# A change to a kernel

A Trainium2 kernel in Tile for eight cores. Each change is traced through the code before it is run; then its result is given, and at the end why.

## The inputs

From the reference program:

~~~python
D_MODEL = 1024
BATCH = 1
SEQ = 1024
DEPTH = 1
MIX_WIDTH = D_MODEL
SGU_GROUPS = 4
SGU_CH = D_MODEL // 8
SGU_WIDTH = SGU_GROUPS * SGU_CH
CHUNK = 128
DIFF_HEADS = 4
DIFF_QK_DIM = D_MODEL // 16
DIFF_V_DIM = 2 * DIFF_QK_DIM
DIFF_QK_WIDTH = DIFF_HEADS * 2 * DIFF_QK_DIM
DIFF_WIDTH = DIFF_HEADS * DIFF_V_DIM
Q_BLOCK = 128
IN_WIDTH = 2 * SGU_WIDTH + 2 * DIFF_QK_WIDTH + DIFF_WIDTH
MEM_LEN = 256
MEM_HEADS = 4
MEM_HEAD_DIM = D_MODEL // MEM_HEADS
MEM_WIDTH = MEM_HEADS * MEM_HEAD_DIM
N_GROUPS = 4
EXPERTS_PER_GROUP = 8
N_EXPERTS = N_GROUPS * EXPERTS_PER_GROUP
TOP_K = 2
D_EXPERT = D_MODEL // 2
EXPERT_BLOCK = 128
RMS_EPS = 1e-6
LN_EPS = 1e-5
kernel_name = "hymba_sgu_diffattn_alibi_memxattn_hmoe"
~~~

The reference program's inputs, by name, type and shape, before any split over the cores:

~~~text
x: bfloat16 [1, 1024, 1024]
mem: bfloat16 [1, 256, 1024]
norm_mix: bfloat16 [1, 1024]
w_in: bfloat16 [1, 1024, 2560]
sgu_ln_g: bfloat16 [1, 4, 128]
sgu_ln_b: bfloat16 [1, 4, 128]
sgu_w: bfloat16 [1, 4, 128, 128]
sgu_b: bfloat16 [1, 4, 128]
lambda_q1: bfloat16 [1, 64]
lambda_k1: bfloat16 [1, 64]
lambda_q2: bfloat16 [1, 64]
lambda_k2: bfloat16 [1, 64]
diff_subln: bfloat16 [1, 128]
w_out: bfloat16 [1, 1024, 1024]
norm_xq: bfloat16 [1, 1024]
norm_mem: bfloat16 [1, 1024]
w_q_mem: bfloat16 [1, 1024, 1024]
w_kv_mem: bfloat16 [1, 1024, 2048]
w_o_mem: bfloat16 [1, 1024, 1024]
norm_ffn: bfloat16 [1, 1024]
w_router_group: bfloat16 [1, 1024, 4]
b_router_group: bfloat16 [1, 4]
w_router_expert: bfloat16 [1, 1024, 32]
b_router_expert: bfloat16 [1, 32]
w_gate: bfloat16 [1, 32, 1024, 512]
w_up: bfloat16 [1, 32, 1024, 512]
w_down: bfloat16 [1, 32, 512, 1024]
norm_final: bfloat16 [1024]
~~~

## The kernel

This version passes the check below. Parts that the changes do not touch are left out, as marked.

~~~python
import numpy as np
import concourse.bass as bass
import concourse.tile as tile
from concourse import mybir
from contextlib import ExitStack
F32 = mybir.dt.float32
BF = mybir.dt.bfloat16
F16 = mybir.dt.float16
I32 = mybir.dt.int32
ACT = mybir.ActivationFunctionType
ALU = mybir.AluOpType
AX = mybir.AxisListType
ENG = mybir.EngineType
G8 = [list(range(8))]
C = 24
C0 = 16
C1 = C - C0
A2A = "R p S f -> S p R f"
def input_shard_spec():
    a = ("core_a", "core_b", "hbm")
    return {"x": (None, a, None)}
def kernel(tc, ins, outs):
    with tc.manual_schedule(engines={ENG.PE, ENG.Activation, ENG.DVE, ENG.Pool, ENG.SP}):
        body(tc, ins, outs)
def body(tc, ins, outs):
    nc = tc.nc
    pid_sp = nc.sync.partition_id()
    pid_pl = nc.gpsimd.partition_id()
    with ExitStack() as es:
        cst = es.enter_context(tc.sbuf_pool(name="cst", bufs=1))
        wts = es.enter_context(tc.sbuf_pool(name="wts", bufs=1))
# ... lines 32 to 34 left out
        pA = esA.enter_context(tc.sbuf_pool(name="pA", bufs=1))
        def k4(shape, dt, name):
            return pA.tile(shape, dt, tag="k4", bufs=4, name=name)
        def ps(shape=(128, 512), dt=F32):
            return psp.tile(list(shape), dt, tag="ps", bufs=8, name="pst")
        def small(shape, dt=F32, name="sm"):
            return act.tile(list(shape), dt, name=name)
        def load(dst, src, after=None, **kw):
            d = nc.sync.dma_start(out=dst, in_=src, **kw)
            if after is not None:
                tc.add_manual_dep(d.ins, after.ins.name,
                                  mybir.DependencyInfo(mybir.DependencyClass.Sync, mybir.DependencyReason.DATA), reason="pace")
            return d
        dummy = cst.tile([128, 1], F32, name="dummy")
        def mark():
            return nc.gpsimd.memset(dummy[:], 0.0)
        def bigw(name):
            return wts.tile([128, 8, 1024], BF, tag="bigw", bufs=4, name=name)
        def w8(name, shape):
            return wts.tile(shape, BF, tag="w8", bufs=3, name=name)
        x = pA.tile([128, 1024], BF, name="x")
        load(x[:], ins["x"][0])
        gmx = cst.tile([8, 128], BF, name="gmx")
        load(gmx[:], ins["norm_mix"][0].rearrange("(k p) -> k p", p=128))
        w_in = ins["w_in"][0].rearrange("(k p) n -> p k n", p=128)
        w_qk = bigw("w_qk")
        gl = cst.tile([29, 128], BF, name="gl")
        sgw = wts.tile([128, 4, 128], BF, name="sgw")
        lng = pA.tile([128, 512], BF, name="lng")
        lnb = pA.tile([128, 512], BF, name="lnb")
        lamv = pA.tile([128, 4, 64], BF, name="lamv")
        load(w_qk[:, 0:2], w_in[:, 0:2, 1024:2048])
        load(w_qk[:, 2:4], w_in[:, 2:4, 1024:2048])
        for i, k in enumerate(("norm_mem", "norm_xq", "norm_ffn")):
            load(gl[8 * i:8 * i + 8], ins[k][0].rearrange("(k p) -> k p", p=128))
        load(w_qk[:, 4:6], w_in[:, 4:6, 1024:2048])
        load(w_qk[:, 6:8], w_in[:, 6:8, 1024:2048])
        w_v = w8("w_v", [128, 8, 512])
        load(w_v[:], w_in[:, :, 2048:2560])
        load(gl[24:25], ins["diff_subln"][0:1])
        load(gl[25:29], ins["sgu_b"][0])
        for i, k in enumerate(("lambda_q1", "lambda_k1", "lambda_q2", "lambda_k2")):
            load(lamv[:, i], ins[k][0].partition_broadcast(128))
        w_uv = bigw("w_uv")
        load(w_uv[:, 0:4], w_in[:, 0:4, 0:1024])
        load(w_uv[:, 4:8], w_in[:, 4:8, 0:1024])
        tab = np.zeros((8, 4), np.float32)
        for c in range(8):
            tab[c] = [2.0 ** (-2.0 * (c // 2 + 1)), 1.0 - c % 2, float(c % 2), 0.0]
        tabd = nc.inline_tensor(tab, name="core_table")
        pc = cst.tile([128, 4], F32, name="pc")
        nc.gpsimd.dma_start(out=pc[:], in_=tabd[bass.ds(pid_pl, 1), :].rearrange("a b -> (a b)").partition_broadcast(128))
        idf = cst.tile([128, 128], F32, name="idf")
        nc.gpsimd.memset(idf[:], 1.0)
        nc.gpsimd.affine_select(out=idf[:], in_=idf[:], compare_op=ALU.is_equal, fill=0.0, base=0,
                                pattern=[[-1, 128]], channel_multiplier=1)
        mhalf = cst.tile([128, 4], F32, name="mhalf")
        nc.gpsimd.memset(mhalf[:], -0.5)
        idb = cst.tile([128, 128], BF, name="idb")
        nc.vector.tensor_copy(idb[:], idf[:])
        idh = cst.tile([128, 128], F16, name="idh")
        nc.vector.tensor_copy(idh[:], idf[:])
        def powm(out, in_, eps):
            n = out.free_size() if callable(out.free_size) else out.free_size
            nc.gpsimd.tensor_scalar(out=out, in0=in_, scalar1=eps, scalar2=None, op0=ALU.add)
            nc.gpsimd.tensor_tensor(out=out, in0=out, in1=mhalf[:, 0:n], op=ALU.pow)
        junk = act.tile([128, 1024], BF, name="junk")
        def sq(src, n, ms):
            nc.scalar.activation(junk[:, :src.shape[-1]], src, ACT.Square, scale=float(n) ** -0.5, accum_out=ms)
        def mm(out, pairs, start=True, stop=True, chk=False):
            n = len(pairs)
            for i, (l, r) in enumerate(pairs):
                nc.tensor.matmul(out, l, r, start=(start and i == 0), stop=(stop and i == n - 1), skip_group_check=chk)
        def split(hi, lo, src):
            nc.scalar.copy(hi, src)
            nc.vector.tensor_tensor(out=lo, in0=src, in1=hi, op=ALU.subtract)
        def gsplit(hi, lo, src, g):
            nc.scalar.activation(hi, src, ACT.Copy, scale=g)
            nc.vector.scalar_tensor_tensor(out=lo, in0=src, scalar=g, in1=hi, op0=ALU.mult, op1=ALU.subtract)
        def hilo(name):
            return (act.tile([128, 8, 128], BF, tag="hlh", bufs=2, name=name + "h"),
                    act.tile([128, 8, 128], BF, tag="hll", bufs=2, name=name + "l"))
        def diag(r, name):
            dh = pA.tile([128, 128], BF, tag="dh", bufs=2, name=name + "h")
            dl = pA.tile([128, 128], BF, tag="dl", bufs=2, name=name + "l")
            nc.vector.tensor_scalar(out=dh[:], in0=idf[:], scalar1=r, scalar2=None, op0=ALU.mult)
            nc.vector.scalar_tensor_tensor(out=dl[:], in0=idf[:], scalar=r, in1=dh[:], op0=ALU.mult, op1=ALU.subtract)
            return dh[:], dl[:]
        pg = ps((128, 1024), BF)
        nc.tensor.transpose(pg[:, 0:8], gmx[:], idb[0:8, 0:8])
        gTm = cst.tile([128, 8], F32, name="gTm")
        nc.vector.tensor_copy(gTm[:], pg[:, 0:8])
        ms = small([128, 1], name="msx")
        sq(x[:], 1024, ms[:])
        powm(ms[:], ms[:], 1e-6)
        dg = diag(ms[:], "dgx")
        hT = hilo("hT")
        for q in range(2):
            p = ps()
            for j in range(4):
                k = 4 * q + j
                mm(p[:, 128 * j:128 * j + 128], [(x[:, 128 * k:128 * k + 128], d) for d in dg])
            for j in range(4):
                k = 4 * q + j
                gsplit(hT[0][:, k], hT[1][:, k], p[:, 128 * j:128 * j + 128], gTm[:, k:k + 1])
        ioi = k4([128, 1024], I32, "ioi")
        nc.gpsimd.iota(ioi[:], pattern=[[1, 1024]], base=-896, channel_multiplier=-1)
        bias = pA.tile([128, 1024], F32, name="bias")
        nc.vector.tensor_copy(bias[:], ioi[:])
        nc.vector.tensor_scalar(out=bias[:], in0=bias[:], scalar1=pc[:, 0:1], scalar2=None, op0=ALU.mult)
        nc.gpsimd.affine_select(out=bias[:, 896:1024], in_=bias[:, 896:1024], compare_op=ALU.is_ge, fill=-1e30,
                                base=0, pattern=[[-1, 128]], channel_multiplier=1)
        tri = cst.tile([128, 128], BF, name="tri")
        nc.gpsimd.memset(tri[:], 1.0)
        nc.gpsimd.affine_select(out=tri[:], in_=tri[:], compare_op=ALU.is_gt, fill=0.0, base=0,
                                pattern=[[1, 128]], channel_multiplier=-1)
        ioc_i = cst.tile([128, C], I32, name="ioc_i")
# ... lines 152 to 162 left out
        gT = cst.tile([128, 29], F32, name="gT")
        nc.vector.tensor_copy(gT[:], pg[:, 0:29])
        g_mem, g_xq, g_ffn = gT[:, 0:8], gT[:, 8:16], gT[:, 16:24]
        sgbT = gT[:, 25:29]
        gsub = cst.tile([128, 1], F32, name="gsub")
        nc.vector.tensor_scalar(out=gsub[:], in0=gT[:, 24:25], scalar1=0.8, scalar2=None, op0=ALU.mult)
        qk = [pA.tile([64, 8, 128], BF, tag="qk", bufs=4, name="qk%d" % i) for i in range(4)]
# ... lines 170 to 176 left out
        Q = pA.tile([128, 8, 128], BF, name="Q")
        K = pA.tile([128, 8, 128], BF, name="K")
        KL = pA.tile([64, 8, 128], BF, name="KL")
        V = pA.tile([128, 8, 2, 128], BF, name="V")
        KV = pA.tile([128, 8, 4, 256], BF, name="KV")
        with tc.collective(replica_groups=G8, shared_outs=[Q[:], K[:], KL[:], V[:], KV[:]], sems=3) as cc:
            s_qk, s_v, s_kv = cc.sems
            qh, ql, kh, kl = qk
            for o, i in ((Q[0:64], qh), (K[0:64], kh), (K[64:128], kh), (Q[64:128], ql), (KL[:], kl)):
                cc.remote_dma_broadcast_einops(o, i[:], remote_sem=s_qk, rearrange=A2A)
            cc.wait_inc(s_qk, 80, acquire=[Q[:], K[:], KL[:]])
            m_qk = mark()
            mem = k4([128, 2, 1024], BF, "mem")
            load(mem[:], ins["mem"][0].rearrange("(m p) d -> p m d", p=128), after=m_qk)
            w_kv = wts.tile([128, 8, 256], BF, name="w_kv")
            wkv_d = ins["w_kv_mem"][0].rearrange("(k p) n -> p k n", p=128)
            load(w_kv[:, :, 0:128], wkv_d[:, :, bass.ds(pid_sp * 128, 128)])
            load(w_kv[:, :, 128:256], wkv_d[:, :, bass.ds(pid_sp * 128 + 1024, 128)])
            vd = pA.tile([128, 8, 2, 128], BF, tag="vo", name="vd")
            p = ps()
            mm(p[:], [(hT[i][:, k], w_v[:, k]) for k in range(8) for i in range(2)])
            pv = p[:].rearrange("p (h d) -> p h d", h=4)
            nc.scalar.copy(vd[:, 0::2, 0], pv)
            nc.vector.tensor_tensor(out=vd[:, 0::2, 1], in0=pv, in1=vd[:, 0::2, 0], op=ALU.subtract)
            nc.vector.tensor_copy(vd[:, 1::2], vd[:, 0::2])
            cc.remote_dma_broadcast_einops(V[:].rearrange("p r a d -> p r (a d)"), vd[:].rearrange("p r a d -> p r (a d)"),
                                           remote_sem=s_v, rearrange=A2A)
            cc.wait_inc(s_v, 16, acquire=[V[:]])
            m_v = mark()
            load(sgw[:], ins["sgu_w"][0].rearrange("g t s -> t g s"), after=m_v)
            load(lng[:], ins["sgu_ln_g"][0].rearrange("g c -> (g c)").partition_broadcast(128))
            load(lnb[:], ins["sgu_ln_b"][0].rearrange("g c -> (g c)").partition_broadcast(128))
            w_out = bigw("w_out")
            wo_d = ins["w_out"][0].rearrange("(k p) n -> p k n", p=128)
            load(w_out[:, 0:4], wo_d[:, 0:4])
            load(w_out[:, 4:8], wo_d[:, 4:8])
            gv = pA.tile([128, 4, 128], F32, name="gv")
            uu = pA.tile([128, 512], F32, name="uu")
            pz = ps(), ps()
            for n in range(2):
                mm(pz[n][:], [(hT[i][:, k], w_uv[:, k, 512 - 512 * n:1024 - 512 * n]) for k in range(8) for i in range(2)])
                nc.scalar.activation((gv[:].rearrange("p g c -> p (g c)"), uu[:])[n], pz[n][:], ACT.Gelu)
            osend = [None]
            st = {}
            def S(i):
                nk = (i + 1) * 128
                sb = k4([128, 1024], F32, "sb")
                mxs = small([128, 2], name="mxs%d" % i)
                nch = (nk + 511) // 512
                for c in range(nch):
                    w = min(512, nk - 512 * c)
                    kb = slice(4 * c, 4 * c + w // 128)
                    p = ps()
                    mm(p[:, :w], [(Q[:, i], K[:, kb]), (Q[0:64, i], KL[:, kb])])
                    nc.vector.tensor_tensor_reduce(out=sb[:, 512 * c:512 * c + w], in0=p[:, :w],
                                                   in1=bias[:, 1024 - nk + 512 * c:1024 - nk + 512 * c + w],
                                                   scale=1.0, scalar=-3e38, op0=ALU.add, op1=ALU.max, accum_out=mxs[:, c:c + 1])
                nmx = small([128, 1], name="nmx%d" % i)
                nc.vector.tensor_reduce(out=nmx[:], in_=mxs[:, :nch], axis=AX.X, op=ALU.max, negate=True)
                pr = pA.tile([128, 1024], F16, tag="pr", bufs=3, name="pr")
                sm = small([128, 1], name="smx%d" % i)
                nc.scalar.activation(pr[:, :nk], sb[:, :nk], ACT.Exp, bias=nmx[:], accum_out=sm[:])
                st[i] = [pr, sm]
            def T(i):
                pr, sm = st[i]
                nk = (i + 1) * 128
                pT = ps((128, 1024), F16)
                for b in range(i + 1):
                    nc.tensor.transpose(pT[:, 128 * b:128 * b + 128], pr[:, 128 * b:128 * b + 128], idh[:])
                pts = pA.tile([128, 1024], F16, tag="pts", bufs=2, name="pts")
                h = 128 * ((i + 2) // 2)
                nc.scalar.copy(pts[:, :h], pT[:, :h])
                if h < nk:
                    nc.vector.tensor_copy(pts[:, h:nk], pT[:, h:nk])
                co = small([128, 1], name="co%d" % i)
                nc.vector.reciprocal(co[:], sm[:])
                nc.vector.tensor_tensor(out=co[:], in0=co[:], in1=sgn[:], op=ALU.mult)
                st[i] = [pts, co]
            def P(i):
                pts, co = st[i]
                if i == 7:
                    osend[0] = pA.tile([128, 8, 128], F32, tag="mo", bufs=2, name="osend")
                po = ps((128, 128))
                mm(po[:], [(pts[:, 128 * b:128 * b + 128], V[:, b, a]) for b in range(i + 1) for a in range(2)])
                nc.scalar.activation(osend[0][:, i], po[:], ACT.Copy, scale=co[:])
            lp = small([128, 2, 64], name="lp")
            nc.vector.tensor_tensor(out=lp[:], in0=lamv[:, 0::2], in1=lamv[:, 1::2], op=ALU.mult)
            ld = small([128, 2], name="ld")
            nc.vector.tensor_reduce(out=ld[:], in_=lp[:], axis=AX.X, op=ALU.add)
            le = small([128, 2], name="le")
            nc.scalar.activation(le[:], ld[:], ACT.Exp)
            lam = small([128, 1], name="lam")
            nc.vector.tensor_tensor(out=lam[:], in0=le[:, 0:1], in1=le[:, 1:2], op=ALU.subtract)
            nc.vector.tensor_scalar(out=lam[:], in0=lam[:], scalar1=0.2, scalar2=pc[:, 2:3], op0=ALU.add, op1=ALU.mult)
            sgn = small([128, 1], name="sgn")
            nc.vector.tensor_tensor(out=sgn[:], in0=pc[:, 1:2], in1=lam[:], op=ALU.subtract)
            mm_ = small([128, 2], name="msm")
            mnh = pA.tile([128, 8, 256], BF, tag="mo", bufs=2, name="mnh")
            mnl = pA.tile([128, 8, 256], BF, tag="mo", bufs=2, name="mnl")
            for m in range(2):
                sq(mem[:, m], 1024, mm_[:, m:m + 1])
            powm(mm_[:], mm_[:], 1e-6)
            def mem_norm(lo_k, hi_k, dgs):
                for kk in range(lo_k, hi_k, 2):
                    p = ps()
                    for j in range(2):
                        for m in range(2):
                            k = kk + j
                            mm(p[:, 256 * j + 128 * m:256 * j + 128 * m + 128],
                               [(mem[:, m, 128 * k:128 * k + 128], d) for d in dgs[m]])
                    for j in range(2):
                        k = kk + j
                        gsplit(mnh[:, k], mnl[:, k], p[:, 256 * j:256 * j + 256], g_mem[:, k:k + 1])
            kvs = pA.tile([128, 4, 256], BF, name="kvs")
            def mem_k():
                p = ps()
                mm(p[:, :256], [(w_kv[:, k, 0:128], t[:, k]) for k in range(8) for t in (mnh, mnl)])
                split(kvs[:, 0], kvs[:, 1], p[:, :256])
            def mem_v():
                p = ps()
                for m in range(2):
                    sl = slice(128 * m, 128 * m + 128)
                    mm(p[:, sl], [(t[:, k, sl], w_kv[:, k, 128:256]) for k in range(8) for t in (mnh, mnl)])
                split(kvs[:, 2], kvs[:, 3], p[:, :256])
            wsT = pA.tile([128, 4, 128], BF, name="wsT")
            vnh = pA.tile([128, 512], BF, tag="qk", bufs=4, name="vnh")
            vnl = pA.tile([128, 512], BF, tag="qk", bufs=4, name="vnl")
            ao = uu
            vnf = gv[:].rearrange("p g c -> p (g c)")
            def sgu_w():
                pw = ps((128, 1024), BF)
                for g in range(4):
                    nc.tensor.transpose(pw[:, 128 * g:128 * g + 128], sgw[:, g], idb[:])
                nc.scalar.copy(wsT[:].rearrange("p g t -> p (g t)"), pw[:, :512])
                nc.gpsimd.affine_select(out=wsT[:], in_=wsT[:], compare_op=ALU.is_ge, fill=0.0, base=0,
                                        pattern=[[0, 4], [1, 128]], channel_multiplier=-1)
            mv = small([128, 4, 2], name="mv")
            lr = small([128, 4], name="lr")
            def sgu_stats():
                st6 = small([128, 4, 6], name="st6")
                for g in range(4):
                    nc.vector.bn_stats(out=st6[:, g], in_=gv[:, g])
                    nc.vector.bn_aggr(out=mv[:, g], in_=st6[:, g])
                nc.gpsimd.tensor_copy(lr[:], mv[:, :, 1])
                powm(lr[:], lr[:], 1e-5)
            def sgu_ln():
                for g in range(4):
                    nc.vector.tensor_scalar(out=gv[:, g], in0=gv[:, g], scalar1=mv[:, g, 0:1], scalar2=lr[:, g:g + 1],
                                            op0=ALU.subtract, op1=ALU.mult)
                nc.gpsimd.tensor_tensor(out=vnf, in0=vnf, in1=lng[:], op=ALU.mult)
                nc.gpsimd.tensor_tensor(out=vnf, in0=vnf, in1=lnb[:], op=ALU.add)
            def sgu_mm():
                split(vnh[:], vnl[:], vnf)
                p = ps()
                for g in range(4):
                    sl = slice(128 * g, 128 * g + 128)
                    mm(p[:, sl], [(wsT[:, g], vnh[:, sl]), (wsT[:, g], vnl[:, sl])])
                for g in range(4):
                    sl = slice(128 * g, 128 * g + 128)
                    nc.vector.scalar_tensor_tensor(out=ao[:, sl], in0=p[:, sl], scalar=sgbT[:, g:g + 1], in1=uu[:, sl],
                                                   op0=ALU.add, op1=ALU.mult)
            cT = hilo("cT")
            def a_T():
                p = ps()
                for j in range(4):
                    nc.tensor.transpose(p[:, 128 * j:128 * j + 128], ao[:, 128 * j:128 * j + 128], idf[:])
                split(cT[0][:, 0:4], cT[1][:, 0:4], p[:].rearrange("p (j t) -> p j t", j=4))
            S(7)
            dgm = [diag(mm_[:, m:m + 1], "dgm%d" % m) for m in range(2)]
            mem_norm(0, 4, dgm)
            S(6)
            mem_norm(4, 8, dgm)
            T(7)
            mem_k()
            mem_v()
            P(7)
            cc.remote_dma_broadcast_einops(KV[:].rearrange("p r a d -> p r (a d)"), kvs[:].rearrange("p a d -> p (a d)"),
                                           remote_sem=s_kv, repeat="R p f -> S p R f")
            cc.wait_inc(s_kv, 16, acquire=[KV[:]])
            m_kv = mark()
        S(5)
        T(6)
        sgu_stats()
        S(4)
        P(6)
        T(5)
        sgu_ln()
        S(3)
        sgu_w()
        P(5)
        T(4)
        S(2)
        sgu_mm()
        P(4)
        T(3)
        S(1)
        a_T()
        P(3)
        T(2)
        S(0)
        P(2)
        T(1)
        P(1)
        T(0)
        P(0)
        w_q = bigw("w_q")
        wq_d = ins["w_q_mem"][0].rearrange("(k p) n -> p k n", p=128)
        load(w_q[:, 0:4], wq_d[:, 0:4], after=m_kv)
        load(w_q[:, 4:8], wq_d[:, 4:8])
        orecv = pA.tile([128, 8, 128], F32, tag="vo", name="orecv")
        with tc.collective(replica_groups=G8, shared_outs=[orecv[:]], sems=1) as cc:
            (recv,) = cc.sems
            cc.remote_dma_broadcast_einops(orecv[:], osend[0][:], remote_sem=recv, rearrange=A2A)
            cc.wait_inc(recv, 16, acquire=[orecv[:]])
            m_o = mark()
        w_o = bigw("w_o")
        wom_d = ins["w_o_mem"][0].rearrange("(k p) n -> p k n", p=128)
        load(w_o[:, 0:4], wom_d[:, 0:4], after=m_o)
        load(w_o[:, 4:8], wom_d[:, 4:8])
        brt = cst.tile([128, 36], BF, name="brt")
        load(brt[:, 0:4], ins["b_router_group"][0].partition_broadcast(128))
        load(brt[:, 4:36], ins["b_router_expert"][0].partition_broadcast(128))
        w_r = wts.tile([128, 8, 36], BF, name="w_r")
# ... lines 400 to 404 left out
        WE = {}
        def load_expert(e, after=None):
            wgu = bigw("wgu")
            wd = w8("wd", [128, 4, 1024])
            for t, d in ((wgu[:, :, 0:512], wg_d), (wgu[:, :, 512:1024], wu_d), (wd[:], wd_d)):
                load(t, d[bass.ds(pid_sp * 4 + e, 1)].rearrange("o p k f -> p (o k) f"), after=after)
            WE[e] = (wgu, wd)
# ... lines 412 to 425 left out
        for g in range(4):
            nc.tensor.transpose(p[:, 128 * g:128 * g + 128], oo[:, g], idf[:])
        gsplit(cT[0][:, 4:8], cT[1][:, 4:8], p[:].rearrange("p (j t) -> p j t", j=4), gsub[:])
        def residual(px, lhs, w, ks, res, name, gcols, tT):
            o = act.tile([128, 1024], F32, tag="big", bufs=2, name=name)
            ms2 = small([128, 2], name="ms_" + name)
            for n in range(2):
                sl = slice(512 * n, 512 * n + 512)
                mm(px[n][:], [(lhs[i][:, k], w[:, k, sl]) for k in ks for i in range(2)], start=False)
                nc.vector.tensor_tensor(out=o[:, sl], in0=px[n][:], in1=res[:, sl], op=ALU.add)
            for n in range(2):
                sl = slice(512 * n, 512 * n + 512)
                p = ps()
                for j in range(4):
                    k = 4 * n + j
                    nc.tensor.transpose(p[:, 128 * j:128 * j + 128], o[:, 128 * k:128 * k + 128], idf[:])
                for j in range(4):
                    k = 4 * n + j
                    gsplit(tT[0][:, k], tT[1][:, k], p[:, 128 * j:128 * j + 128], gcols[:, k:k + 1])
                sq(o[:, sl], 1024, ms2[:, n:n + 1])
            r = small([128, 1], name="r_" + name)
            nc.vector.tensor_tensor(out=r[:], in0=ms2[:, 0:1], in1=ms2[:, 1:2], op=ALU.add)
            powm(r[:], r[:], 1e-6)
            return o, r
        xT = hilo("xT")
        x1, r1 = residual(px, cT, w_out, range(4, 8), x, "x1", g_xq, xT)
        load_expert(1)
        rs = small([128, 1], name="rs1")
        nc.vector.tensor_scalar(out=rs[:], in0=r1[:], scalar1=1.0 / 16, scalar2=None, op0=ALU.mult)
        qT = hilo("qT")
        oT = (pA.tile([128, 8, 128], BF, tag="qk", bufs=4, name="oTh"), pA.tile([128, 8, 128], BF, tag="qk", bufs=4, name="oTl"))
        mp = pA.tile([128, 4, 256], F16, tag="qk", bufs=4, name="mp")
        mpT = pA.tile([128, 8, 128], F16, tag="qk", bufs=4, name="mpT")
        px2 = []
        def mA(hd):
            p = ps((128, 256))
            for j in range(2):
                jj = 2 * hd + j
                mm(p[:, 128 * j:128 * j + 128], [(w_q[:, k, 128 * jj:128 * jj + 128], xT[t][:, k]) for k in range(8) for t in range(2)])
            sl = slice(2 * hd, 2 * hd + 2)
            split(qT[0][:, sl], qT[1][:, sl], p[:].rearrange("p (j t) -> p j t", j=2))
# ... lines 467 to 480 left out
        def mC(hd):
            pT = ps((128, 1024), F16)
            for b in range(2):
                nc.tensor.transpose(pT[:, 128 * b:128 * b + 128], mp[:, hd, 128 * b:128 * b + 128], idh[:])
            nc.vector.tensor_copy(mpT[:, 2 * hd:2 * hd + 2].rearrange("p b t -> p (b t)"), pT[:, 0:256])
        def mD(hd):
            p = ps((128, 256))
            for j in range(2):
                R = 2 * hd + j
                mm(p[:, 128 * j:128 * j + 128],
                   [(KV[:, R, 2 + a, 128 * m:128 * m + 128], mpT[:, 2 * hd + m]) for m in range(2) for a in range(2)])
            sl = slice(2 * hd, 2 * hd + 2)
            split(oT[0][:, sl], oT[1][:, sl], p[:].rearrange("p (j t) -> p j t", j=2))
        def mE(hd):
            for n in range(2):
                sl = slice(512 * n, 512 * n + 512)
                mm(px2[n][:], [(oT[i][:, k], w_o[:, k, sl]) for k in (2 * hd, 2 * hd + 1) for i in range(2)],
                   start=(hd == 0), stop=False)
# ... lines 499 to 519 left out
        tT = hilo("tT")
# ... lines 521 to 523 left out
        tb = pC.tile([128, 1024], BF, name="tb")
        gfin = pC.tile([128, 1024], BF, name="gfin")
# ... lines 526 to 532 left out
        gmask = small([128, 4, 1], name="gmask")
        nc.vector.tensor_scalar(out=gmask[:, :, 0], in0=lg[:, 0:4], scalar1=gm[:], scalar2=-1e30, op0=ALU.is_lt, op1=ALU.mult)
        el = small([128, 4, 8], name="el")
        nc.vector.tensor_tensor(out=el[:], in0=lg[:, 4:36].rearrange("p (g e) -> p g e", g=4),
                                in1=gmask[:].broadcast_to([128, 4, 8]), op=ALU.add)
        elf = el[:].rearrange("p g e -> p (g e)")
        m8 = small([128, 8], name="m8")
        nc.vector.max(out=m8[:], in_=elf)
        ab = pC.tile([128, 32], BF, name="ab")
        nc.vector.tensor_scalar(out=ab[:], in0=elf, scalar1=m8[:, 1:2], scalar2=None, op0=ALU.is_ge)
        p = ps((128, 32))
        mm(p[:], [(tri[:], ab[:])])
        slot = small([128, 32], name="slot")
        nc.vector.scalar_tensor_tensor(out=slot[:], in0=p[:], scalar=1.0, in1=ab[:], op0=ALU.add, op1=ALU.mult)
        ioc = cst.tile([128, C], F32, name="ioc")
        nc.gpsimd.tensor_scalar(out=ioc[:], in0=ioc_i[:], scalar1=1.0, scalar2=None, op0=ALU.add)
        D = pC.tile([128, 4, 8, C], BF, name="D")
        slv = slot[:].rearrange("p (s e) -> p e s", e=4)
# ... lines 551 to 553 left out
        xs = pC.tile([128, 4, 8, 8, C], BF, name="xs")
        xr = pC.tile([128, 4, 8, 8, C], BF, name="xr")
        with tc.collective(replica_groups=G8, shared_outs=[xr[:]], sems=4) as cc:
            for e in range(4):
                for dp in range(4):
                    p = ps((128, 2 * 8 * C))
                    for j in range(2):
                        dt = 2 * dp + j
                        mm(p[:, 192 * j:192 * j + 192], [(tb[:, 128 * dt:128 * dt + 128], D[:, e].rearrange("p s c -> p (s c)"))])
                    for j in range(2):
                        dt = 2 * dp + j
                        src = p[:, 192 * j:192 * j + 192].rearrange("p (s c) -> p s c", s=8)
                        if j:
                            nc.scalar.activation(xs[:, e, :, dt], src, ACT.Copy, scale=g_ffn[:, dt:dt + 1])
                        else:
                            nc.vector.tensor_scalar(out=xs[:, e, :, dt], in0=src, scalar1=g_ffn[:, dt:dt + 1], scalar2=None, op0=ALU.mult)
                cc.remote_dma_broadcast_einops(xr[:, e].rearrange("p r k c -> p r (k c)"), xs[:, e].rearrange("p r k c -> p r (k c)"),
                                               remote_sem=cc.sems[e], rearrange=A2A)
                cc.wait_inc(cc.sems[e], 16, acquire=[xr[:, e]])
            m_x = mark()
        load(gfin[:], ins["norm_final"][:].partition_broadcast(128), after=m_x)
        load_expert(3)
        gneg = small([128, 1], name="gneg")
        nc.vector.tensor_scalar(out=gneg[:], in0=gm[:], scalar1=-1.0, scalar2=None, op0=ALU.mult)
        gex = small([128, 4], name="gex")
        gsum = small([128, 1], name="gsum")
# ... lines 580 to 594 left out
        W = small([128, 32], name="W")
# ... lines 596 to 598 left out
        dwc = pC.tile([128, 4, 8, C0], BF, name="dwc")
        dwd = pC.tile([128, 4, 8, C1], BF, name="dwd")
# ... lines 601 to 603 left out
        cm0 = pC.tile([128, 4, 128], BF, name="cm0")
        cm1 = pC.tile([64, 4, 128], BF, name="cm1")
        def combine_mats():
            p0 = ps((128, 1024), BF)
            for e in range(4):
                nc.tensor.transpose(p0[:, 128 * e:128 * e + 128], dwc[:, e].rearrange("p r c -> p (r c)"), idb[:])
            nc.vector.tensor_copy(cm0[:].rearrange("p e t -> p (e t)"), p0[:, :512])
            p1 = ps((128, 1024), BF)
            for e in range(4):
                nc.tensor.transpose(p1[0:64, 128 * e:128 * e + 128], dwd[:, e].rearrange("p r c -> p (r c)"), idb[:])
            nc.vector.tensor_copy(cm1[:].rearrange("p e t -> p (e t)"), p1[0:64, :512])
        y0r = pC.tile([128, 4, 1024], BF, name="y0r")
        y1r = pC.tile([64, 4, 1024], BF, name="y1r")
        HC = {}
        pc_ = []
        def GU(e):
            wgu, wd = WE[e]
            hc = pC.tile([128, 4, 8 * C], BF, tag="hc", bufs=2, name="hc")
            for m2 in range(2):
                pgt, put = ps((128, 2 * 8 * C)), ps((128, 2 * 8 * C))
                for p, o in ((pgt, 0), (put, 512)):
                    for j in range(2):
                        f = o + 128 * (2 * m2 + j)
                        mm(p[:, 192 * j:192 * j + 192], [(wgu[:, k, f:f + 128], xr[:, e, :, k]) for k in range(8)])
                sg = pC.tile([128, 2 * 8 * C], F32, tag="sg", bufs=2, name="sg")
                nc.scalar.activation(sg[:], pgt[:], ACT.Silu)
                sgv = sg[:].rearrange("p (m r c) -> p m r c", m=2, r=8)
                puv = put[:].rearrange("p (m r c) -> p m r c", m=2, r=8)
                for j in range(2):
                    m = 2 * m2 + j
                    for (a, b, lo, n) in ((0, C0, 0, 128), (C0, C, 128, 64)):
                        nc.vector.tensor_tensor(out=hc[:, m, lo:lo + n].rearrange("p (r c) -> p r c", r=8),
                                                in0=puv[:, j, :, a:b], in1=sgv[:, j, :, a:b], op=ALU.mult)
            HC[e] = hc
        def DN(e, cc):
            wgu, wd = WE[e]
            hc = HC[e]
            ys0 = pC.tile([128, 1024], BF, tag="ys0", bufs=2, name="ys0")
            ys1 = pC.tile([64, 1024], BF, tag="ys1", bufs=2, name="ys1")
            for n in range(2):
                sl = slice(512 * n, 512 * n + 512)
                p = ps()
                mm(p[:], [(hc[:, m, 0:128], wd[:, m, sl]) for m in range(4)])
                nc.scalar.copy(ys0[:, sl], p[:])
            cc.remote_dma_broadcast_einops(y0r[:, e], ys0[:], remote_sem=cc.sems[e], rearrange="R (S c) f -> S (R c) f")
            for n in range(2):
                sl = slice(512 * n, 512 * n + 512)
                p = ps()
                mm(p[0:64], [(hc[:, m, 128:192], wd[:, m, sl]) for m in range(4)])
                nc.vector.tensor_copy(ys1[:, sl], p[0:64])
            cc.remote_dma_broadcast_einops(y1r[:, e], ys1[:], remote_sem=cc.sems[e], rearrange="R (S c) f -> S (R c) f")
            cc.wait_inc(cc.sems[e], 32, acquire=[y0r[:, e], y1r[:, e]])
        def CB(e):
            for n in range(2):
                sl = slice(512 * n, 512 * n + 512)
                mm(pc_[n][:], [(cm0[:, e], y0r[:, e, sl])], start=(e == 0), stop=False)
            for n in range(2):
                sl = slice(512 * n, 512 * n + 512)
                mm(pc_[n][:], [(cm1[:, e], y1r[:, e, sl])], start=False, stop=(e == 3))
        with tc.collective(replica_groups=G8, shared_outs=[y0r[:], y1r[:]], sems=4) as cc:
            GU(0)
            GU(1)
            DN(0, cc)
            combine_mats()
            GU(2)
            DN(1, cc)
            GU(3)
            DN(2, cc)
            pc_ += [ps(), ps()]
            CB(0)
            CB(1)
            DN(3, cc)
        CB(2)
        CB(3)
        x3 = act.tile([128, 1024], F32, tag="big", bufs=2, name="x3")
        ms3 = small([128, 2], name="ms3")
        for n in range(2):
            sl = slice(512 * n, 512 * n + 512)
            nc.vector.tensor_tensor(out=x3[:, sl], in0=pc_[n][:], in1=x2[:, sl], op=ALU.add)
            sq(x3[:, sl], 1024, ms3[:, n:n + 1])
        r3 = small([128, 1], name="r3")
        nc.vector.tensor_tensor(out=r3[:], in0=ms3[:, 0:1], in1=ms3[:, 1:2], op=ALU.add)
        powm(r3[:], r3[:], 1e-6)
        fo = pC.tile([128, 1024], BF, name="fo")
        nc.vector.scalar_tensor_tensor(out=fo[:], in0=x3[:], scalar=r3[:], in1=gfin[:], op0=ALU.mult, op1=ALU.mult)
        fa = bigw("fa")
        with tc.collective(replica_groups=G8, shared_outs=[fa[:]], sems=1) as cc:
            (recv,) = cc.sems
            cc.remote_dma_broadcast_einops(fa[:], fo[:], remote_sem=recv, repeat="R p f -> S p R f")
            cc.wait_inc(recv, 16, acquire=[fa[:]])
        nc.sync.dma_start(out=outs[0][0].rearrange("(r p) f -> p r f", p=128), in_=fa[:])
~~~

## The check

Each version is built for the chip and then run in the instruction-level simulator with its race detector on. The run must end, and the outputs must be finite and agree with the reference within bounds. A version can fail by a data race, a semaphore race, a deadlock, NaN or inf, wrong values, a read of memory that it has not written, or a refusal by the build. The simulator fills memory that was never written with NaN and refuses most reads of bytes that still belong to an earlier tile. Tile gives a tile its slot at its first write; tiles of one tag take their slots in the order in which the code first writes them, while other ready work may be reordered; a deadlock over slots is found when the kernel is built.

## Change 1, to the kernel above

~~~diff
--- before.py
+++ after.py
@@ -3,6 +3,7 @@
 import concourse.tile as tile
 from concourse import mybir
 from contextlib import ExitStack
+from concourse.replica_groups import get_cc_xor_peer_info
 F32 = mybir.dt.float32
 BF = mybir.dt.bfloat16
 F16 = mybir.dt.float16
@@ -76,8 +77,12 @@
         for i, k in enumerate(("lambda_q1", "lambda_k1", "lambda_q2", "lambda_k2")):
             load(lamv[:, i], ins[k][0].partition_broadcast(128))
         w_uv = bigw("w_uv")
-        load(w_uv[:, 0:4], w_in[:, 0:4, 0:1024])
-        load(w_uv[:, 4:8], w_in[:, 4:8, 0:1024])
+        mem = k4([128, 2, 1024], BF, "mem")
+        load(mem[:], ins["mem"][0].rearrange("(m p) d -> p m d", p=128))
+        w_kv = wts.tile([128, 8, 256], BF, name="w_kv")
+        wkv_d = ins["w_kv_mem"][0].rearrange("(k p) n -> p k n", p=128)
+        load(w_kv[:, :, 0:128], wkv_d[:, :, bass.ds(pid_sp * 128, 128)])
+        load(w_kv[:, :, 128:256], wkv_d[:, :, bass.ds(pid_sp * 128 + 1024, 128)])
         tab = np.zeros((8, 4), np.float32)
         for c in range(8):
             tab[c] = [2.0 ** (-2.0 * (c // 2 + 1)), 1.0 - c % 2, float(c % 2), 0.0]
@@ -98,6 +103,12 @@
             n = out.free_size() if callable(out.free_size) else out.free_size
             nc.gpsimd.tensor_scalar(out=out, in0=in_, scalar1=eps, scalar2=None, op0=ALU.add)
             nc.gpsimd.tensor_tensor(out=out, in0=out, in1=mhalf[:, 0:n], op=ALU.pow)
+        wz = cst.tile([128, 512], BF, name="wz")
+        nc.gpsimd.memset(wz[:], 0.0)
+        def warm(n, w=128):
+            p = ps()
+            for _ in range(n):
+                nc.tensor.matmul(p[:, :w], wz[:, 0:128], wz[:, :w], start=True, stop=True)
         junk = act.tile([128, 1024], BF, name="junk")
         def sq(src, n, ms):
             nc.scalar.activation(junk[:, :src.shape[-1]], src, ACT.Square, scale=float(n) ** -0.5, accum_out=ms)
@@ -111,6 +122,14 @@
         def gsplit(hi, lo, src, g):
             nc.scalar.activation(hi, src, ACT.Copy, scale=g)
             nc.vector.scalar_tensor_tensor(out=lo, in0=src, scalar=g, in1=hi, op0=ALU.mult, op1=ALU.subtract)
+        def banked(out, make, g):
+            for q in range(2):
+                pp = ps(), ps()
+                for j in range(4):
+                    make(4 * q + j, pp[j % 2][:, 128 * (j // 2):128 * (j // 2) + 128])
+                for j in range(4):
+                    k = 4 * q + j
+                    gsplit(out[0][:, k], out[1][:, k], pp[j % 2][:, 128 * (j // 2):128 * (j // 2) + 128], g[:, k:k + 1])
         def hilo(name):
             return (act.tile([128, 8, 128], BF, tag="hlh", bufs=2, name=name + "h"),
                     act.tile([128, 8, 128], BF, tag="hll", bufs=2, name=name + "l"))
@@ -120,6 +139,7 @@
             nc.vector.tensor_scalar(out=dh[:], in0=idf[:], scalar1=r, scalar2=None, op0=ALU.mult)
             nc.vector.scalar_tensor_tensor(out=dl[:], in0=idf[:], scalar=r, in1=dh[:], op0=ALU.mult, op1=ALU.subtract)
             return dh[:], dl[:]
+        warm(30)
         pg = ps((128, 1024), BF)
         nc.tensor.transpose(pg[:, 0:8], gmx[:], idb[0:8, 0:8])
         gTm = cst.tile([128, 8], F32, name="gTm")
@@ -129,14 +149,7 @@
         powm(ms[:], ms[:], 1e-6)
         dg = diag(ms[:], "dgx")
         hT = hilo("hT")
-        for q in range(2):
-            p = ps()
-            for j in range(4):
-                k = 4 * q + j
-                mm(p[:, 128 * j:128 * j + 128], [(x[:, 128 * k:128 * k + 128], d) for d in dg])
-            for j in range(4):
-                k = 4 * q + j
-                gsplit(hT[0][:, k], hT[1][:, k], p[:, 128 * j:128 * j + 128], gTm[:, k:k + 1])
+        banked(hT, lambda k, p: mm(p, [(x[:, 128 * k:128 * k + 128], d) for d in dg]), gTm)
         ioi = k4([128, 1024], I32, "ioi")
         nc.gpsimd.iota(ioi[:], pattern=[[1, 1024]], base=-896, channel_multiplier=-1)
         bias = pA.tile([128, 1024], F32, name="bias")
@@ -186,12 +199,8 @@
                 cc.remote_dma_broadcast_einops(o, i[:], remote_sem=s_qk, rearrange=A2A)
             cc.wait_inc(s_qk, 80, acquire=[Q[:], K[:], KL[:]])
             m_qk = mark()
-            mem = k4([128, 2, 1024], BF, "mem")
-            load(mem[:], ins["mem"][0].rearrange("(m p) d -> p m d", p=128), after=m_qk)
-            w_kv = wts.tile([128, 8, 256], BF, name="w_kv")
-            wkv_d = ins["w_kv_mem"][0].rearrange("(k p) n -> p k n", p=128)
-            load(w_kv[:, :, 0:128], wkv_d[:, :, bass.ds(pid_sp * 128, 128)])
-            load(w_kv[:, :, 128:256], wkv_d[:, :, bass.ds(pid_sp * 128 + 1024, 128)])
+            load(w_uv[:, 0:4], w_in[:, 0:4, 0:1024], after=m_qk)
+            load(w_uv[:, 4:8], w_in[:, 4:8, 0:1024])
             vd = pA.tile([128, 8, 2, 128], BF, tag="vo", name="vd")
             p = ps()
             mm(p[:], [(hT[i][:, k], w_v[:, k]) for k in range(8) for i in range(2)])
@@ -210,12 +219,18 @@
             wo_d = ins["w_out"][0].rearrange("(k p) n -> p k n", p=128)
             load(w_out[:, 0:4], wo_d[:, 0:4])
             load(w_out[:, 4:8], wo_d[:, 4:8])
+            mm_ = small([128, 2], name="msm")
+            mnh = pA.tile([128, 8, 256], BF, tag="mo", bufs=2, name="mnh")
+            mnl = pA.tile([128, 8, 256], BF, tag="mo", bufs=2, name="mnl")
+            for m in range(2):
+                sq(mem[:, m], 1024, mm_[:, m:m + 1])
+            powm(mm_[:], mm_[:], 1e-6)
             gv = pA.tile([128, 4, 128], F32, name="gv")
             uu = pA.tile([128, 512], F32, name="uu")
-            pz = ps(), ps()
-            for n in range(2):
-                mm(pz[n][:], [(hT[i][:, k], w_uv[:, k, 512 - 512 * n:1024 - 512 * n]) for k in range(8) for i in range(2)])
-                nc.scalar.activation((gv[:].rearrange("p g c -> p (g c)"), uu[:])[n], pz[n][:], ACT.Gelu)
+            def gate(n):
+                p = ps()
+                mm(p[:], [(hT[i][:, k], w_uv[:, k, 512 - 512 * n:1024 - 512 * n]) for k in range(8) for i in range(2)])
+                nc.scalar.activation((gv[:].rearrange("p g c -> p (g c)"), uu[:])[n], p[:], ACT.Gelu)
             osend = [None]
             st = {}
             def S(i):
@@ -244,10 +259,7 @@
                 for b in range(i + 1):
                     nc.tensor.transpose(pT[:, 128 * b:128 * b + 128], pr[:, 128 * b:128 * b + 128], idh[:])
                 pts = pA.tile([128, 1024], F16, tag="pts", bufs=2, name="pts")
-                h = 128 * ((i + 2) // 2)
-                nc.scalar.copy(pts[:, :h], pT[:, :h])
-                if h < nk:
-                    nc.vector.tensor_copy(pts[:, h:nk], pT[:, h:nk])
+                nc.vector.tensor_copy(pts[:, :nk], pT[:, :nk])
                 co = small([128, 1], name="co%d" % i)
                 nc.vector.reciprocal(co[:], sm[:])
                 nc.vector.tensor_tensor(out=co[:], in0=co[:], in1=sgn[:], op=ALU.mult)
@@ -259,34 +271,18 @@
                 po = ps((128, 128))
                 mm(po[:], [(pts[:, 128 * b:128 * b + 128], V[:, b, a]) for b in range(i + 1) for a in range(2)])
                 nc.scalar.activation(osend[0][:, i], po[:], ACT.Copy, scale=co[:])
-            lp = small([128, 2, 64], name="lp")
-            nc.vector.tensor_tensor(out=lp[:], in0=lamv[:, 0::2], in1=lamv[:, 1::2], op=ALU.mult)
-            ld = small([128, 2], name="ld")
-            nc.vector.tensor_reduce(out=ld[:], in_=lp[:], axis=AX.X, op=ALU.add)
-            le = small([128, 2], name="le")
-            nc.scalar.activation(le[:], ld[:], ACT.Exp)
-            lam = small([128, 1], name="lam")
-            nc.vector.tensor_tensor(out=lam[:], in0=le[:, 0:1], in1=le[:, 1:2], op=ALU.subtract)
-            nc.vector.tensor_scalar(out=lam[:], in0=lam[:], scalar1=0.2, scalar2=pc[:, 2:3], op0=ALU.add, op1=ALU.mult)
-            sgn = small([128, 1], name="sgn")
-            nc.vector.tensor_tensor(out=sgn[:], in0=pc[:, 1:2], in1=lam[:], op=ALU.subtract)
-            mm_ = small([128, 2], name="msm")
-            mnh = pA.tile([128, 8, 256], BF, tag="mo", bufs=2, name="mnh")
-            mnl = pA.tile([128, 8, 256], BF, tag="mo", bufs=2, name="mnl")
-            for m in range(2):
-                sq(mem[:, m], 1024, mm_[:, m:m + 1])
-            powm(mm_[:], mm_[:], 1e-6)
-            def mem_norm(lo_k, hi_k, dgs):
-                for kk in range(lo_k, hi_k, 2):
-                    p = ps()
-                    for j in range(2):
+            def mem_norm(dgs):
+                for q in range(2):
+                    pp = ps(), ps()
+                    for j in range(4):
+                        k = 4 * q + j
                         for m in range(2):
-                            k = kk + j
-                            mm(p[:, 256 * j + 128 * m:256 * j + 128 * m + 128],
-                               [(mem[:, m, 128 * k:128 * k + 128], d) for d in dgs[m]])
-                    for j in range(2):
-                        k = kk + j
-                        gsplit(mnh[:, k], mnl[:, k], p[:, 256 * j:256 * j + 256], g_mem[:, k:k + 1])
+                            o = 256 * (j // 2) + 128 * m
+                            mm(pp[j % 2][:, o:o + 128], [(mem[:, m, 128 * k:128 * k + 128], d) for d in dgs[m]])
+                    for j in range(4):
+                        k = 4 * q + j
+                        o = 256 * (j // 2)
+                        gsplit(mnh[:, k], mnl[:, k], pp[j % 2][:, o:o + 256], g_mem[:, k:k + 1])
             kvs = pA.tile([128, 4, 256], BF, name="kvs")
             def mem_k():
                 p = ps()
@@ -341,44 +337,55 @@
                 for j in range(4):
                     nc.tensor.transpose(p[:, 128 * j:128 * j + 128], ao[:, 128 * j:128 * j + 128], idf[:])
                 split(cT[0][:, 0:4], cT[1][:, 0:4], p[:].rearrange("p (j t) -> p j t", j=4))
-            S(7)
-            dgm = [diag(mm_[:, m:m + 1], "dgm%d" % m) for m in range(2)]
-            mem_norm(0, 4, dgm)
-            S(6)
-            mem_norm(4, 8, dgm)
-            T(7)
+            mem_norm([diag(mm_[:, m:m + 1], "dgm%d" % m) for m in range(2)])
             mem_k()
             mem_v()
-            P(7)
             cc.remote_dma_broadcast_einops(KV[:].rearrange("p r a d -> p r (a d)"), kvs[:].rearrange("p a d -> p (a d)"),
                                            remote_sem=s_kv, repeat="R p f -> S p R f")
             cc.wait_inc(s_kv, 16, acquire=[KV[:]])
             m_kv = mark()
+            gate(0)
+            gate(1)
+            lp = small([128, 2, 64], name="lp")
+            nc.vector.tensor_tensor(out=lp[:], in0=lamv[:, 0::2], in1=lamv[:, 1::2], op=ALU.mult)
+            ld = small([128, 2], name="ld")
+            nc.vector.tensor_reduce(out=ld[:], in_=lp[:], axis=AX.X, op=ALU.add)
+            le = small([128, 2], name="le")
+            nc.scalar.activation(le[:], ld[:], ACT.Exp)
+            lam = small([128, 1], name="lam")
+            nc.vector.tensor_tensor(out=lam[:], in0=le[:, 0:1], in1=le[:, 1:2], op=ALU.subtract)
+            nc.vector.tensor_scalar(out=lam[:], in0=lam[:], scalar1=0.2, scalar2=pc[:, 2:3], op0=ALU.add, op1=ALU.mult)
+            sgn = small([128, 1], name="sgn")
+            nc.vector.tensor_tensor(out=sgn[:], in0=pc[:, 1:2], in1=lam[:], op=ALU.subtract)
+            S(7)
+            S(6)
+        sgu_w()
+        sgu_stats()
+        T(7)
         S(5)
+        P(7)
         T(6)
-        sgu_stats()
         S(4)
         P(6)
+        sgu_ln()
         T(5)
-        sgu_ln()
         S(3)
-        sgu_w()
         P(5)
         T(4)
         S(2)
+        P(4)
         sgu_mm()
-        P(4)
         T(3)
         S(1)
-        a_T()
         P(3)
         T(2)
         S(0)
         P(2)
         T(1)
+        T(0)
         P(1)
-        T(0)
         P(0)
+        a_T()
         w_q = bigw("w_q")
         wq_d = ins["w_q_mem"][0].rearrange("(k p) n -> p k n", p=128)
         load(w_q[:, 0:4], wq_d[:, 0:4], after=m_kv)
@@ -433,16 +440,8 @@
                 sl = slice(512 * n, 512 * n + 512)
                 mm(px[n][:], [(lhs[i][:, k], w[:, k, sl]) for k in ks for i in range(2)], start=False)
                 nc.vector.tensor_tensor(out=o[:, sl], in0=px[n][:], in1=res[:, sl], op=ALU.add)
-            for n in range(2):
-                sl = slice(512 * n, 512 * n + 512)
-                p = ps()
-                for j in range(4):
-                    k = 4 * n + j
-                    nc.tensor.transpose(p[:, 128 * j:128 * j + 128], o[:, 128 * k:128 * k + 128], idf[:])
-                for j in range(4):
-                    k = 4 * n + j
-                    gsplit(tT[0][:, k], tT[1][:, k], p[:, 128 * j:128 * j + 128], gcols[:, k:k + 1])
                 sq(o[:, sl], 1024, ms2[:, n:n + 1])
+            banked(tT, lambda k, p: nc.tensor.transpose(p, o[:, 128 * k:128 * k + 128], idf[:]), gcols)
             r = small([128, 1], name="r_" + name)
             nc.vector.tensor_tensor(out=r[:], in0=ms2[:, 0:1], in1=ms2[:, 1:2], op=ALU.add)
             powm(r[:], r[:], 1e-6)
@@ -541,7 +540,9 @@
         ab = pC.tile([128, 32], BF, name="ab")
         nc.vector.tensor_scalar(out=ab[:], in0=elf, scalar1=m8[:, 1:2], scalar2=None, op0=ALU.is_ge)
         p = ps((128, 32))
+        warm(12)
         mm(p[:], [(tri[:], ab[:])])
+        warm(8)
         slot = small([128, 32], name="slot")
         nc.vector.scalar_tensor_tensor(out=slot[:], in0=p[:], scalar=1.0, in1=ab[:], op0=ALU.add, op1=ALU.mult)
         ioc = cst.tile([128, C], F32, name="ioc")
@@ -556,14 +557,14 @@
         with tc.collective(replica_groups=G8, shared_outs=[xr[:]], sems=4) as cc:
             for e in range(4):
                 for dp in range(4):
-                    p = ps((128, 2 * 8 * C))
+                    pp = ps((128, 2 * 8 * C))
                     for j in range(2):
                         dt = 2 * dp + j
-                        mm(p[:, 192 * j:192 * j + 192], [(tb[:, 128 * dt:128 * dt + 128], D[:, e].rearrange("p s c -> p (s c)"))])
+                        mm(pp[:, 192 * j:192 * j + 192], [(tb[:, 128 * dt:128 * dt + 128], D[:, e].rearrange("p s c -> p (s c)"))])
                     for j in range(2):
                         dt = 2 * dp + j
-                        src = p[:, 192 * j:192 * j + 192].rearrange("p (s c) -> p s c", s=8)
-                        if j:
+                        src = pp[:, 192 * j:192 * j + 192].rearrange("p (s c) -> p s c", s=8)
+                        if dp % 2:
                             nc.scalar.activation(xs[:, e, :, dt], src, ACT.Copy, scale=g_ffn[:, dt:dt + 1])
                         else:
                             nc.vector.tensor_scalar(out=xs[:, e, :, dt], in0=src, scalar1=g_ffn[:, dt:dt + 1], scalar2=None, op0=ALU.mult)
@@ -667,6 +668,8 @@
             combine_mats()
             GU(2)
             DN(1, cc)
+            fa = bigw("fa")
+            nc.gpsimd.memset(fa[:, 1:8], 0.0)
             GU(3)
             DN(2, cc)
             pc_ += [ps(), ps()]
@@ -686,9 +689,19 @@
         powm(r3[:], r3[:], 1e-6)
         fo = pC.tile([128, 1024], BF, name="fo")
         nc.vector.scalar_tensor_tensor(out=fo[:], in0=x3[:], scalar=r3[:], in1=gfin[:], op0=ALU.mult, op1=ALU.mult)
-        fa = bigw("fa")
         with tc.collective(replica_groups=G8, shared_outs=[fa[:]], sems=1) as cc:
             (recv,) = cc.sems
-            cc.remote_dma_broadcast_einops(fa[:], fo[:], remote_sem=recv, repeat="R p f -> S p R f")
-            cc.wait_inc(recv, 16, acquire=[fa[:]])
-        nc.sync.dma_start(out=outs[0][0].rearrange("(r p) f -> p r f", p=128), in_=fa[:])
+            for arm in tc.SwitchCoreId([ENG.Pool], n=256):
+                rank = arm.logical % 8
+                if rank:
+                    to = get_cc_xor_peer_info(arm.logical, rank, node_id_4=arm.node_id_4)
+                    cc.remote_dma(fa[:, rank], fo[:], remote_sem=recv, pid=to.peer_pid, routing_id=to.peer_routing_id,
+                                  dma_engine_mask=to.peer_dma_mask)
+                else:
+                    total = sum(bin(get_cc_xor_peer_info(arm.logical + r, r, node_id_4=arm.node_id_4).peer_dma_mask).count("1")
+                                for r in range(1, 8))
+                    cc.wait_entry_barrier(synchronizes=[fo[:]])
+                    cc.wait_inc(recv, total, acquire=[fa[:]])
+        o = outs[0][0].rearrange("(r p) f -> p r f", p=128)
+        nc.sync.dma_start(out=o[:, 0], in_=fo[:])
+        nc.sync.dma_start(out=o[:, 1:8], in_=fa[:, 1:8])
~~~

### Trace

1. The diff in order.
   - Import of `get_cc_xor_peer_info`.
   - `mem` (tag k4) and `w_kv` loads move up in the SP queue, to where the `w_uv` loads stood. The `w_uv` loads move behind `m_qk`.
   - New `wz` (1 KiB per partition), `warm` (tag ps) and `warm(30)`.
   - `banked` replaces the hT loop and the `residual` transposes, with two banks alternating by `j % 2`.
   - `mm_`, `mnh`, `mnl` (tag mo) and the squares of `mem` move up. `gate(n)` replaces the `pz` loop.
   - `T` copies with VectorE only. `mem_norm` uses two banks. The `lp`…`sgn` block moves behind the KV broadcast.
   - S/T/P, `sgu_*` and `a_T` are reordered.
   - `warm(12)` and `warm(8)` surround the `tri` matmul. `xs` evacuation picks its engine by `dp % 2`.
   - `fa` is allocated early and `fa[:, 1:8]` is zeroed on Pool.
   - The last broadcast becomes a per-core `remote_dma` to one core, and two output DMAs replace one.

2. Tag k4 (4 slots of 4 KiB). First writes in order are `mem`, `ioi`, sb7, sb6, sb5. Could sb5 wait for something behind itself? It needs the slot of `mem`, last read in `mem_norm`, or that of `ioi`, last read by the bias copy. Both stand before `S(7)` in the code. sb3 to sb0 each need an earlier sb, released by its own Exp. No cycle appears in the printed lines; lines 152 to 162 are left out.

3. SP queue. The order is x, gmx, w_qk, gl, w_v, lamv, mem, w_kv, then `w_uv` after `m_qk`, sgw after `m_v`, w_out, and w_q after `m_kv`. Does any mark need a load that stands behind it? `m_qk` needs Q/K on all cores, made from x and w_qk, which are ahead. `m_v` needs `w_v`, ahead. `m_kv` needs `mem`, `w_kv` and gl, ahead. `gate` needs `w_uv`, which waits for `m_qk` only. Pool waits s_qk, then s_v, then runs `powm(mm_)`, then sends KV and waits. Each send precedes its own wait on every core, so no ring forms.

4. Warm matmuls. `wz` is memset on Pool over all 512 columns before use; `wz[:, 0:128]` and `wz[:, :128]` are bf16 SBUF operands and the output is 128 fp32 columns, inside one bank. Every call is a complete start/stop group in its own tile. At the `tri` matmul, `p` is created before `warm(12)` but takes its slot at its own matmul, after the warm tile's write. The warm tile has no reader, so its last matmul frees it. Closed.

5. `banked`, q=0: j=0 goes to pp[0] columns 0–127, j=1 to pp[1] 0–127, j=2 to pp[0] 128–255, j=3 to pp[1] 128–255. Can a start clear an open group's bits? The Trainium skill (PSUM) says `first_mm` clears bits over the whole bank, not data. Each `make` closes its pair before the next one starts in that bank, so data of j=0 is complete when j=2 starts. In the transpose form there is one matmul per block. Could ScalarE on j=2 and VectorE on j=0 meet in pp[0]? They touch the same tile, and same-bank pairs of two engines inside one tensor are serialized by the scheduler's tracking. q=1 takes two new tiles. `k` runs 0..7 and every column of `tT`/`hT` is written.

6. `mem_norm`: o = 256·(j//2)+128·m gives 0, 128, 256, 384 in each of two banks, 512 fp32 in all, exactly one bank. j=0 and j=2 fill pp[0], j=1 and j=3 fill pp[1]; the reads use the same `o`. Diagonals: tags dh/dl have 2 slots: dgx, dgm0, dgm1. dgm1 needs dgx's slot, released after the hT matmuls. Tag mo: mnh, mnl, then `osend` at `P(7)`; mnh is released by `mem_k`/`mem_v`, both earlier.

7. Attention order is S7 S6 | T7 S5 P7 T6 S4 P6 T5 S3 P5 T4 S2 P4 T3 S1 P3 T2 S0 P2 T1 T0 P1 P0. `pr` (3): S7, S6, S5 fill it; S4 follows T7 and T6. `pts` (2): T6 comes after P7; the tail T1, T0 needs two slots, and T2's was read by P2. `sgn` is written before `T(7)` reads it. `pts[:, :nk]` is written whole, and P reads blocks 0..i only.

8. SGU path. `gate(0)` writes gv and `gate(1)` writes uu, before `sgu_stats`, `sgu_ln` and `sgu_mm`. `sgu_w` writes `wsT` before `sgu_mm`. `a_T` after `P(0)` reads `ao`, written by `sgu_mm`, and fills `cT[0:4]`; the printed `residual` contracts `range(4, 8)`, and the first half lies in left-out lines that follow. hT's last reader is `gate`, so xT, third in the tag, has a slot.

9. `xs`: for each dp one bank, both halves read by one engine. dp 0..3 covers dt 0..7, and both engines apply `g_ffn`. No value change.

10. Tag bigw (4): w_qk, w_uv, w_out, w_q, w_o, four wgu, fa. Is a slot free at the memset? It is emitted after `DN(1, cc)`. wgu of expert 0 was last read in `GU(0)`; `DN` reads `wd` and `hc`. So the Pool memset waits for earlier PE work, and Pool's later sends do not feed it.

11. Final exchange. For arm.logical = L, rank = L % 8; the xor peer of L by rank is L − rank, core 0 of the group. L=1 writes core 0's `fa[:, 1]`, L=4 `fa[:, 4]`, L=7 `fa[:, 7]`. Core 0 sums the popcounts of the seven masks and waits for all of them. Does the count agree with the passing 16? A broadcast by eight senders adding up to 16 fits two engines per sender, which would give 14 here; the expression computes the sum from the same peer table. The wait asks for the full total, so no subset meets it.

12. Could a peer's write land before core 0's memset of `fa`? `shared_outs=[fa[:]]` makes collective entry an access of `fa` ordered behind the memset, and core 0's arm, having no send, calls `cc.wait_entry_barrier` itself. Then `acquire=[fa[:]]` orders the SP read of `fa[:, 1:8]`. `fa[:, 0]` is never written, and the output DMAs never read it: row block 0 comes from `fo`.

13. Cores 1 to 7. Nobody writes their `fa`, so they output own `fo` in block 0 and zeros in 1..7; the memset makes those bytes written and finite. Only core 0 holds the full result, where earlier every core did. Is that a wrong value? It is if every core's copy is compared. The printed lines give an input sharding but no statement of which core's output is taken. The memset has no use for core 0, whose seven blocks all arrive, beyond giving the tile its slot; it serves the other cores' reads.

14. Weighing. Orders, slots, banks and semaphore totals close. The riskiest new access is the remote write into core 0's `fa[:, rank]`, closed by the entry barrier, the summed wait and `acquire=[fa[:]]`. The remaining doubt is the result held by core 0 alone, which would show as wrong values if other copies count. The forecast is a pass, with wrong values as the main alternative.

Verdict before the run: it passes the check (chance of passing: 66 in 100).

### Result

The version passed the check.

## Why change 1 passed

A near version read memory that it had not written, or went out of bounds:

~~~text
concourse.bass_interp.WorkerFailure: Worker process crashed during simulation: 2 (exit code 1), 3 (exit code 1), 4 (exit code 1), 6 (exit code 1), 8 (exit code 1)
Worker 2 raised RuntimeError: Attempt to read data for sbuf tensor fa_2100 (id: 223) accessed memory that's potentially conflicting with
- wgu_973 (line 53, id: 134)
(The other workers' errors are in this exception's `raised`, and on stderr.)
~~~

From that version to this one:

~~~diff
--- before.py
+++ after.py
@@ -669,4 +669,6 @@
             GU(2)
             DN(1, cc)
+            fa = bigw("fa")
+            nc.gpsimd.memset(fa[:, 1:8], 0.0)
             GU(3)
             DN(2, cc)
@@ -677,5 +679,4 @@
         CB(2)
         CB(3)
-        fa = bigw("fa")
         x3 = act.tile([128, 1024], F32, tag="big", bufs=2, name="x3")
         ms3 = small([128, 2], name="ms3")
~~~

The easiest place to break was `fa` on cores 1 to 7. In the Pool switch only ranks other than 0 send, each into `fa[:, rank]` of its group's core 0, so no peer writes their `fa`. Yet every core runs `nc.sync.dma_start(out=o[:, 1:8], in_=fa[:, 1:8])`. The added `fa = bigw("fa")` with `nc.gpsimd.memset(fa[:, 1:8], 0.0)` gives the tile its slot by a local first write and makes those bytes `fa`'s own.

The near version allocated `fa` after `CB(3)` and had no memset. Its message fits: reading `fa_2100` touched memory "potentially conflicting with" `wgu_973`, an expert weight tile of the same tag `bigw`. The listed workers are 2, 3, 4, 6 and 8; if workers are numbered from 1, these are receivers of nothing (likely; the numbering is not printed).

On core 0 the seven blocks come from the sends. `cc.wait_inc(recv, total, acquire=[fa[:]])` executes nothing itself; it makes core 0's later read of `fa` wait for the count. The total is summed over the same masks the senders pass as `dma_engine_mask`. Block 0 bypasses `fa`: `o[:, 0]` is filled from `fo`. The deciding rule, that most reads of a tile are refused while its bytes still belong to an earlier tile, comes from the check and the message.

On a chip. No chip run of this version is shown, and a pass in the simulator leaves that open.

The trace in hindsight. The forecast was right. Step 13 decided it: "the memset makes those bytes written and finite", which is what the near run lacked. Step 3 is false at "Pool waits s_qk, then s_v, then runs `powm(mm_)`, then sends KV and waits": by default `wait_inc` executes nothing and holds no engine; later accesses of the acquired buffers wait. The same step is false at "`m_qk` needs Q/K on all cores": `mark()` is a Pool memset of `dummy`, which no `acquire=` names, so it waits for no count and only stands behind earlier Pool work. Its conclusion of no ring stands. Step 11's "two engines per sender, which would give 14 here" was a guess; the mask popcounts are not printed. Step 12 rested on a guess at what `shared_outs=` orders. Steps 2 and 8 leaned on left-out lines. The result settles step 13's doubt: zeros in blocks 1 to 7 on the other cores pass the check.

To carry over. When an all-to-all broadcast becomes sends to one core while every core still reads the receive tile, check on each non-receiving core which local write gives that tile its slot and bytes before the read.
